# A change to a kernel

A Trainium2 kernel in raw Bass. Each change is traced through the code before it is run; then its result is given, and at the end why.

## The inputs

From the reference program:

~~~python
D_MODEL = 1024
BATCH = 1
SEQ = 512
DEPTH = 1
N_MIXERS = 4
N_HEADS_PER_MIXER = 4
N_HEADS_TOTAL = N_MIXERS * N_HEADS_PER_MIXER
HEAD_DIM = D_MODEL // N_HEADS_TOTAL
GROUP_W = N_HEADS_PER_MIXER * HEAD_DIM
MIX_WIDTH = N_MIXERS * GROUP_W
PROJ_W = 12 * GROUP_W + N_HEADS_PER_MIXER
DIL_PATTERNS = ((128, 1), (512, 4), (2048, 16))
DIFF_DIM = HEAD_DIM // 2
MOBA_BLOCK = 256
MOBA_TOPK = 3
Q_BLOCK = 128
N_BUCKETS = 32
MAX_DISTANCE = 2048
N_BIAS_HEADS = 3 * N_HEADS_PER_MIXER
N_GROUPS = 4
EXPERTS_PER_GROUP = 8
N_EXPERTS = N_GROUPS * EXPERTS_PER_GROUP
TOP_K_INNER = 2
D_EXPERT = D_MODEL // 4
RMS_EPS = 1e-6
NEG_INF = -1e30
kernel_name = "hybrid_dilated_diff_moba_fox_hmoe"
_drawn_inputs = setup_inputs
def setup_inputs(seed: int = 0) -> dict:
    key = jax.random.key(seed)
    ks = jax.random.split(key, 21)
    f32 = jnp.float32
    def nrm(k, shape, scale):
        return jax.random.normal(k, shape, f32) * scale
    return {
        "x": nrm(ks[0], (BATCH, SEQ, D_MODEL), 1.0),
        "rel_bias": nrm(ks[1], (N_BUCKETS, N_BIAS_HEADS), 0.5),
        "ln1": 1.0 + nrm(ks[2], (DEPTH, D_MODEL), 0.02),
        "w_in": nrm(ks[3], (DEPTH, D_MODEL, PROJ_W), D_MODEL ** -0.5),
        "w_out": nrm(ks[4], (DEPTH, MIX_WIDTH, D_MODEL), MIX_WIDTH ** -0.5),
        "lam_q1": nrm(ks[5], (DEPTH, DIFF_DIM), 0.1),
        "lam_k1": nrm(ks[6], (DEPTH, DIFF_DIM), 0.1),
        "lam_q2": nrm(ks[7], (DEPTH, DIFF_DIM), 0.1),
        "lam_k2": nrm(ks[8], (DEPTH, DIFF_DIM), 0.1),
        "subln_g": 1.0 + nrm(ks[9], (DEPTH, HEAD_DIM), 0.02),
        "b_forget": 2.0 + nrm(ks[10], (DEPTH, N_HEADS_PER_MIXER), 0.1),
        "ln2": 1.0 + nrm(ks[11], (DEPTH, D_MODEL), 0.02),
        "w_group": nrm(ks[12], (DEPTH, D_MODEL, N_GROUPS), D_MODEL ** -0.5),
        "b_group": nrm(ks[13], (DEPTH, N_GROUPS), 0.01),
        "w_expert": nrm(ks[14], (DEPTH, D_MODEL, N_EXPERTS), D_MODEL ** -0.5),
        "b_expert": nrm(ks[15], (DEPTH, N_GROUPS, EXPERTS_PER_GROUP), 0.01),
        "w_gate": nrm(ks[16], (DEPTH, N_EXPERTS, D_MODEL, D_EXPERT), D_MODEL ** -0.5),
        "w_up": nrm(ks[17], (DEPTH, N_EXPERTS, D_MODEL, D_EXPERT), D_MODEL ** -0.5),
        "w_down": nrm(ks[18], (DEPTH, N_EXPERTS, D_EXPERT, D_MODEL), D_EXPERT ** -0.5),
        "ln_f": 1.0 + nrm(ks[19], (D_MODEL,), 0.02),
    }
def setup_inputs(seed=0):
    import zlib
    import numpy as np
    out = dict(_drawn_inputs(seed))
    spreads = {}
    factors = {'lam_q2': 4.813,
     'lam_k2': 5.969,
     'subln_g': 3.496,
     'b_forget': 25.424,
     'b_group': 27.539,
     'b_expert': 7.411,
     'ln_f': 8.024,
     'ln2': 2.823}
    for name, (base, spread) in spreads.items():
        noise = np.random.default_rng([zlib.crc32(name.encode()), seed]).standard_normal(out[name].shape)
        drawn = base * np.exp(spread * noise) if base else spread * noise
        out[name] = __import__('jax').numpy.asarray(drawn.astype(out[name].dtype))
    for name, factor in factors.items():
        out[name] = (out[name] * factor).astype(out[name].dtype)
    return out
~~~

## The kernel

This version passes the check below. Parts that the changes do not touch are left out, as marked.

~~~python
import math
from contextlib import ExitStack
import concourse.bass as bass
from concourse import mybir
ALU = mybir.AluOpType
ACT = mybir.ActivationFunctionType
AX = mybir.AxisListType
F32 = mybir.dt.float32
BF16 = mybir.dt.bfloat16
U32 = mybir.dt.uint32
I32 = mybir.dt.int32
P = 128
S = 512
D = 1024
NT = S // P
KC = D // P
HD = 64
H = 4
GW = H * HD
A, B, C, F = range(4)
BUCKETS = 32
SPAN = S + P - 1
NEG = -1e30
EPS = 1e-6
LAMBDA_INIT = 0.8 - 0.6 * math.exp(-0.3 * 0)
NG, EPG = 4, 8
E = NG * EPG
FE = D // 4
FT = FE // P
PLACE = 64.0
EMPTY = 4096.0
CAP = 64
PAIRS = E // 2
SLOT = KC * GW
NSLOT = 12
EARLY = (4, 5)
def plan_front():
    def project(m, groups):
        return [("proj", m, g, s) for g in groups for s in range(KC)]
# ... lines 40 to 50 left out
    for n in range(n_units + 8):
# ... lines 52 to 68 left out
        if 0 <= i < NT:
# ... lines 70 to 80 left out
            elif r == 2:
# ... lines 82 to 85 left out
                between = half(1)[0:5]
            else:
                between = half(1)[5:]
        third = -(-len(between) // 3)
# ... lines 90 to 106 left out
def uses(plan, kinds):
    at, first = 0, {}
    for item in plan:
        if item[0] in kinds:
            key = item[:3] if item[0] in ("proj", "out") else item
            if key not in first:
                first[key] = at
                at += kinds[item[0]]
    return first, at
def hybrid_layer(nc, x, rel_bias, ln1, w_in, w_out, lam_q1, lam_k1, lam_q2, lam_k2, subln_g, b_forget,
# ... lines 117 to 119 left out
    P_AT, P_N = uses(plan, {"table": 2, "proj": 1, "cb": 1, "out": 1, "route": 1,
                            "rank": 1, "slot": 1, "count": 1})
    T_AT, T_N = uses(plan, {"hT": 2, "turn": 1, "oT": 2, "h2T": 2})
    units = [(n // 16, (n // 4) % 4, n % 4) for n in range(16 * 4)]
    t_of, parts = {}, []
    for n, (m, i, h) in enumerate(units):
        for s in range(2 if m == B else 1):
            t_of[(n, s)] = len(parts)
            parts.append((n, s))
    with ExitStack() as ctx:
        def sb(name, shape, dt=F32):
            return ctx.enter_context(nc.sbuf_tensor(name, shape, dt))
        def sem(name):
            return ctx.enter_context(nc.semaphore(name))
        bank = {b: ctx.enter_context(nc.psum_tensor(f"bank_{b}", [P, 512], F32))
# ... lines 135 to 143 left out
        hT = sb("hT", [P, KC, S])
        xo = sb("xo", [P, NT, D])
        qk = sb("qk", [P, 2, 4, S])
        vv = sb("vv", [P, 2, NT, GW])
# ... lines 148 to 156 left out
        before = sb("before", [P, P])
# ... lines 158 to 169 left out
        ms = sb("ms", [P, 4, NT])
        rs = sb("rs", [P, 3, NT])
        negmax = sb("negmax", [P, len(parts)])
        lsum = sb("lsum", [P, len(parts)])
# ... lines 174 to 211 left out
        gain2 = sqh[:, 0:KC]
        lnfb = gb[:, 0, 2:4, :].rearrange("p a b -> p (a b)")
        yrow = hrow
        gate_act, hid, hidT = (sc[:, z, :].rearrange("p (j f) -> p j f", j=2) for z in range(3))
# ... lines 216 to 218 left out
        ybuf = ring[:, 0:4, :].rearrange("p a b -> p (a b)").rearrange("p (i k n) -> p i k n", i=NT, k=2)
        orow = ring[:, 4:6, :].rearrange("p a b -> p (a b)").rearrange("p (i n) -> p i n", i=NT)
        dense_act = qk[:, 0, 0:2, :]
        dense_hid = qk[:, 0, 2:4, :]
        table_d = nc.dram_tensor("table_scratch", (12, SPAN), F32, kind="Internal").ap()
        h2_d = nc.dram_tensor("h2_scratch", (S, D), F32, kind="Internal").ap()
        y_d = nc.dram_tensor("y_scratch", (2 * S, D), F32, kind="Internal").ap()
        s_xin = [sem(f"s_xin{i}") for i in range(NT)]
        s_tabin, s_ln1b, s_small, s_ln2b, s_lnfb = map(sem, ("s_tabin", "s_ln1b", "s_small", "s_ln2b", "s_lnfb"))
        s_win = [sem(f"s_win{i}") for i in range(12)]
        s_wout = [sem(f"s_wout{i}") for i in range(4)]
        s_strip = [sem(f"s_strip{m}") for m in range(3)]
        s_xres = [sem(f"s_xres{i}") for i in range(2)]
        s_tabout = sem("s_tabout")
        s_h2out = [sem(f"s_h2out{i}") for i in range(NT)]
        s_const, s_pool = sem("s_const"), sem("s_pool")
        s_zraw = sem("s_zraw")
        N_SMALL = 11
        s_sq, s_hrow = sem("s_sq"), sem("s_hrow")
        s_pfull, s_pempty = sem("s_pfull"), sem("s_pempty")
        s_tfull, s_tempty = sem("s_tfull"), sem("s_tempty")
        s_score, s_biased, s_exp, s_mix = map(sem, ("s_score", "s_biased", "s_exp", "s_mix"))
        s_pv, s_onorm = sem("s_pv"), sem("s_onorm")
        s_lam, s_lamexp = sem("s_lam"), sem("s_lamexp")
        s_zin, s_zabs, s_zexp, s_zln, s_lf = map(sem, ("s_zin", "s_zabs", "s_zexp", "s_zln", "s_lf"))
        s_x2, s_sq2, s_h2 = map(sem, ("s_x2", "s_sq2", "s_h2"))
        s_pick, s_gexp, s_spread, s_idx, s_dest, s_crowd = map(
            sem, ("s_pick", "s_gexp", "s_spread", "s_idx", "s_dest", "s_crowd"))
        s_top = sem("s_top")
        s_zeros, s_yzero, s_xzero = map(sem, ("s_zeros", "s_yzero", "s_xzero"))
        s_dve = sem("s_dve")
        s_rs1, s_rs2, s_rs3, s_osq, s_ors, s_root = map(sem, ("s_rs1", "s_rs2", "s_rs3", "s_osq", "s_ors", "s_root"))
        s_scaled = sem("s_scaled")
        s_spare = [sem(f"s_spare{z}") for z in range(2)]
        s_dh2, s_dturn, s_dhT = map(sem, ("s_dh2", "s_dturn", "s_dhT"))
        s_wgu = [sem(f"s_wgu{b}") for b in range(4)]
        s_wdn = [sem(f"s_wdn{b}") for b in range(4)]
        s_xg = [sem(f"s_xg{b}") for b in range(2)]
        s_yst = [sem(f"s_yst{b}") for b in range(2)]
        s_mt, s_mx, s_gu, s_silu, s_hid, s_turned, s_hidT, s_down, s_yd, s_ya = map(
            sem, ("s_mt", "s_mx", "s_gu", "s_silu", "s_hid", "s_turned", "s_hidT", "s_down", "s_yd", "s_ya"))
        s_dw, s_dgu, s_dsilu, s_dhid, s_dy, s_dacc, s_dcur = map(
            sem, ("s_dw", "s_dgu", "s_dsilu", "s_dhid", "s_dy", "s_dacc", "s_dcur"))
        s_yg = [sem(f"s_yg{n}") for n in range(2 * NT)]
        s_sum, s_sq3, s_orow, s_out = map(sem, ("s_sum", "s_sq3", "s_orow", "s_out"))
        def landed(eng, item, n=1):
            eng.wait_ge(s_pempty, P_AT[item] + n)
        def turned(eng, item, n=1):
            eng.wait_ge(s_tempty, T_AT[item] + n)
        win_d = w_in[0].rearrange("(p c) n -> p c n", c=KC)
        wout_d = w_out[0].rearrange("(c p) n -> p c n", p=P)
        def expert_chunks(e, b):
            s = 3 * b
            wide = lambda t: ring[:, t, :].rearrange("p (c f) -> p c f", c=KC)
            return ((wide(s), w_gate[0, bass.ds(e, 1)].rearrange("e (p c) f -> p (e c) f", c=KC)),
                    (wide(s + 1), w_up[0, bass.ds(e, 1)].rearrange("e (p c) f -> p (e c) f", c=KC)),
                    (ring[:, s + 2, :].rearrange("p (a n) -> p a n", a=FT),
                     w_down[0, bass.ds(e, 1)].rearrange("e (a p) n -> p (e a) n", p=P)))
        def load_gate_up(eng, e, b, which=(0, 1)):
            for z in which:
                dst, src = expert_chunks(e, b)[z]
                eng.dma_start(dst, src).then_inc(s_wgu[b], 16)
        def load_spare(eng, z, which):
            src = expert_chunks(EARLY[z], 0)[which][1]
            eng.dma_start(spare[z][which], src).then_inc(s_spare[z], 16)
        def load_down(eng, e, b):
            dst, src = expert_chunks(e, b)[2]
            eng.dma_start(dst, src).then_inc(s_wdn[b], 16)
        def gate_up(b):
            return ring[:, 3 * b:3 * b + 2, :].rearrange("p u (c f) -> p c u f", c=KC)
        def down(b):
            return ring[:, 3 * b + 2, :].rearrange("p (a n) -> p a n", a=FT)
        def pair_before(it, j):
            return (it, 0) if j else (it - 1, 1)
        def strip(m):
            return bass.AP(table_d.tensor, m * H * SPAN, [[1, P], [SPAN, H], [1, S]])
        def falling(v):
            return v[:, :, ::-1]
        def lfb_view(h, i):
            n = NT * h + i
            return hrow[:, n // KC, (n % KC) * P:(n % KC + 1) * P]
# ... lines 300 to 302 left out
        def _(sp):
            for i in range(NT):
                sp.dma_start(xo[:, i, :], x[0, i * P:(i + 1) * P, :]).then_inc(s_xin[i], 16)
                if i == 0:
                    sp.dma_start(lnb[:], ln1.to_broadcast([P, D])).then_inc(s_ln1b, 16)
            for g in range(12):
                wide = g == 11
                sp.dma_start(fv if wide else ring[:, g, :].rearrange("p (c n) -> p c n", c=KC),
                             win_d[:, :, g * GW:(g + 1) * GW + H * wide]).then_inc(s_win[g], 16)
                if g == 2:
# ... lines 313 to 338 left out
            sp.wait_ge(s_biased, t_of[(16 * F - 1, 0)] + 1)
            sp.dma_start(lnfb, ln_f.rearrange("(a n) -> a n", a=1).to_broadcast([P, D])).then_inc(s_lnfb, 16)
            for i in range(2):
                sp.dma_start(xres[:, i], x[0, i * P:(i + 1) * P, :]).then_inc(s_xres[i], 16)
# ... lines 343 to 359 left out
            def pair_gate_up(it, j, done):
                sp.wait_ge(s_gu, done)
                for z in range(2):
                    load_gate_up(sp, 4 * it + (2 * j + z), 2 * j + z)
            def pair_down(it, j):
                sp.wait_ge(s_down, 2 * it + (j - 1))
                for z in range(2):
                    load_down(sp, 4 * it + (2 * j + z), (2 * j + z + 2) % 4)
            pair_gate_up(1, 1, 1)
            pair_down(1, 0)
            pair_gate_up(2, 0, 2)
            pair_down(1, 1)
            with sp.Fori(2, E // 4 - 1, 1) as it:
                pair_gate_up(it, 1, 2 * it)
                pair_down(it, 0)
                pair_gate_up(it + 1, 0, 2 * it + 1)
                pair_down(it, 1)
            last_it = E // 4 - 1
            pair_gate_up(last_it, 1, 2 * last_it)
            pair_down(last_it, 0)
            pair_down(last_it, 1)
            sp.wait_ge(s_crowd, 1)
            sp.wait_ge(s_down, PAIRS)
            with sp.register("sp_crowd") as r:
                sp.reg_load(r, crowd[0:1, 0:1])
                with sp.If(sp.snap(r) > CAP):
                    sp.dma_start(h2rows, h2_d.rearrange("(i p) n -> p i n", p=P)).then_inc(s_dh2, 16)
                    with sp.Fori(0, E, 1) as e:
                        sp.wait_ge(s_dcur, e + 1)
                        for dst, src in expert_chunks(e, 0):
                            sp.dma_start(dst, src).then_inc(s_dw, 16)
                    sp.wait_ge(s_dacc, 2 * NT * E)
            for j in range(2):
                sp.wait_ge(s_yst[j], 16 * (PAIRS // 2))
            for i in range(NT):
                for k in range(2):
                    r0 = k * S + i * P
                    sp.dma_start(ybuf[:, i, k], y_d[r0:r0 + P, :]).then_inc(s_yg[2 * i + k], 16)
            for i in range(NT):
                sp.wait_ge(s_orow, i + 1)
                sp.dma_start(out[0, i * P:(i + 1) * P, :], orow[:, i, :]).then_inc(s_out, 16)
            sp.wait_ge(s_out, 16 * NT)
        @block.gpsimd
        def _(pool):
            for tile, value in blank:
                pool.memset(tile[:], value).then_inc(s_pool, 1)
            pool.iota(iota_e[:], [[1, E]], base=0, channel_multiplier=0,
                      allow_small_or_imprecise_dtypes=True).then_inc(s_const, 1)
            pool.iota(iota_p[:], [[1, E]], base=-int(PLACE), channel_multiplier=0,
                      allow_small_or_imprecise_dtypes=True).then_inc(s_const, 1)
            pool.iota(iota_s[:], [[1, CAP]], base=1, channel_multiplier=0,
                      allow_small_or_imprecise_dtypes=True).then_inc(s_const, 1)
            pool.iota(token[:, :, 0], [[0, NT]], base=0, channel_multiplier=1,
                      allow_small_or_imprecise_dtypes=True).then_inc(s_const, 1)
            pool.memset(token[:, :, 1], 1.0).then_inc(s_const, 1)
            pool.wait_ge(s_pool, len(blank))
            for tile, op, fill, base, step, cm in (
                    (ident, ALU.not_equal, 1.0, 0, -1, 1),
                    (upto, ALU.is_ge, 0.0, 0, 1, -1), (before, ALU.is_gt, 0.0, 0, 1, -1),
                    (future, ALU.is_ge, NEG, P - 1, -1, -1)):
                pool.affine_select(out=tile[:], in_=tile[:], compare_op=op, fill=fill, base=base,
                                   pattern=[[step, tile.shape[1]]], channel_multiplier=cm).then_inc(s_const, 1)
            roots = [0]
            def inverse_root(dst, src, scale):
                n = src.shape[1]
                tmp = rtmp[:, roots[0], 0:n]
                roots[0] += 1
                pool.tensor_scalar(tmp, src, scale, EPS, ALU.mult, ALU.add).then_inc(s_root, 1)
                pool.wait_ge(s_root, roots[0])
                return pool.tensor_tensor(dst, tmp, power[:, 0:n], ALU.pow)
            for item in plan:
                kind = item[0]
                if kind == "ln1":
                    i = item[1]
                    pool.wait_ge(s_sq, i + 1)
                    inverse_root(rs[:, 0, i:i + 1], ms[:, 0, i:i + 1], 1.0).then_inc(s_rs1, 1)
                    if i == NT - 1:
                        pool.memset(zeros, 0.0).then_inc(s_zeros, 1)
                elif kind == "ln2":
                    i = item[1]
                    pool.wait_ge(s_sq2, i + 1)
                    inverse_root(rs[:, 1, i:i + 1], ms[:, 1, i:i + 1], 1.0).then_inc(s_rs2, 1)
                elif kind == "onorm" and item[1] // 4 == B:
                    pool.wait_ge(s_osq, item[1] - 4 * B + 1)
                    inverse_root(onrm[:, 1, :], onrm[:, 0, :], 1.0 / HD).then_inc(s_ors, 1)
            pool.wait_ge(s_score, len(parts))
            pool.memset(xg, 0.0).then_inc(s_xzero, 1)
            def gather(pair):
                pool.indirect_dma_start(out=xg[:, pair % 2], out_offset=None, in_=h2_d[:, :],
                                        in_offset=bass.IndirectOffsetOnAxis(ap=idx[:, pair:pair + 1], axis=0),
                                        bounds_check=S - 1, oob_is_err=False).then_inc(s_xg[pair % 2], 16)
            pool.wait_ge(s_xzero, 1)
            pool.wait_ge(s_idx, 1)
            for i in range(NT):
                pool.wait_ge(s_h2out[i], 16)
            gather(0)
            gather(1)
            pool.wait_ge(s_dest, 1)
            pool.wait_ge(s_yzero, 16)
            for pair in range(PAIRS + 1):
                if pair + 2 < PAIRS:
                    pool.wait_ge(s_mt, 2 * pair + 2)
                    gather(pair + 2)
                if pair:
                    y = pair - 1
                    pool.wait_ge(s_yd, y + 1)
                    pool.wait_ge(s_ya, y + 1)
                    pool.indirect_dma_start(out=y_d[:, :], in_=yrow[:, y % 2, :], in_offset=None,
                                            out_offset=bass.IndirectOffsetOnAxis(ap=dest[:, y:y + 1], axis=0),
                                            bounds_check=2 * S - 1, oob_is_err=False).then_inc(s_yst[y % 2], 16)
            for i in range(NT):
                pool.wait_ge(s_sq3, i + 1)
                inverse_root(rs[:, 2, i:i + 1], ms[:, 2, i:i + 1], 1.0).then_inc(s_rs3, 1)
                if i < NT - 1:
                    pool.wait_ge(s_rs3, i + 1)
                    pool.wait_ge(s_lnfb, 16)
                    pool.tensor_scalar(orow[:, i, :], xo[:, i, :], rs[:, 2, i:i + 1], None, ALU.mult).then_inc(s_scaled, 1)
                    pool.wait_ge(s_scaled, i + 1)
                    pool.tensor_tensor(orow[:, i, :], orow[:, i, :], lnfb, ALU.mult).then_inc(s_orow, 1)
        @block.scalar
        def _(act):
            act.dma_start(onehot_rows, bucket_rows).then_inc(s_tabin, 16)
            act.dma_start(relb[0:BUCKETS, :], rel_bias).then_inc(s_tabin, 16)
            act.dma_start(relb[BUCKETS:BUCKETS + 2, :], bias_cols).then_inc(s_tabin, 16)
            def copy_out(k, dst, src):
                act.wait_ge(s_tfull, k + 1)
                act.activation(dst, src, ACT.Copy).then_inc(s_tempty, 1)
            act.wait_ge(s_pool, len(blank))
            act.activation(lcur[:, 0:1], power[:, 0:1], ACT.Square)
            for item in plan:
                kind = item[0]
                if item == ("proj", A, 0, 0):
                    for z, v in enumerate((lam_q1, lam_k1, lam_q2, lam_k2)):
                        act.dma_start(lamv[:, z, :], v.to_broadcast([P, HD // 2])).then_inc(s_small, 16)
                    act.dma_start(subg[:], subln_g.to_broadcast([P, HD])).then_inc(s_small, 16)
                    act.dma_start(bf[:], b_forget.to_broadcast([P, H])).then_inc(s_small, 16)
                    act.dma_start(wr[:, :, 0:NG], w_group[0].rearrange("(c p) n -> p c n", p=P)).then_inc(s_small, 16)
                    act.dma_start(wr[:, :, NG:], w_expert[0].rearrange("(c p) n -> p c n", p=P)).then_inc(s_small, 16)
                    act.dma_start(gain2, ln2[0].rearrange("(c p) -> p c", p=P),
                                  allow_slow_non_contiguous=True).then_inc(s_small, 16)
                    act.dma_start(rb[:, 0:NG], b_group.to_broadcast([P, NG])).then_inc(s_small, 16)
                    act.dma_start(rb[:, NG:], b_expert[0:1].rearrange("a g e -> a (g e)").to_broadcast([P, E])).then_inc(s_small, 16)
                if kind == "ln1":
                    i = item[1]
                    act.wait_ge(s_xin[i], 16)
                    if i:
                        act.wait_ge(s_sq, i)
                    act.activation(junk[:], xo[:, i, :], ACT.Square, scale=1.0 / 32,
                                   accum_out=ms[:, 0, i:i + 1]).then_inc(s_sq, 1)
                elif kind in ("hT", "h2T"):
# ... lines 510 to 512 left out
                    for z in range(2):
                        k = T_AT[item] + z
                        dst = hT[:, 4 * z:4 * z + 4, i * P:(i + 1) * P] if kind == "hT" else x2T[:, i % 2, 4 * z:4 * z + 4, :]
                        copy_out(k, dst, tbank[k % 2][:].rearrange("p (c t) -> p c t", c=4))
                elif kind == "score":
# ... lines 518 to 521 left out
                    m, i, h = units[n]
                    for s in range(2 if m == B else 1):
                        t = t_of[(n, s)]
                        e = sc[:, t % 4, 0:(i + 1) * P]
                        act.wait_ge(s_biased, t + 1)
                        act.activation(e, e, ACT.Exp, bias=negmax[:, t:t + 1], scale=-1.0,
                                       accum_out=lsum[:, t:t + 1]).then_inc(s_exp, 1)
                elif kind == "turn":
# ... lines 530 to 535 left out
                elif kind == "z":
                    act.wait_ge(s_zin, 1)
                    act.activation(zt[:, 1, :], zt[:, 0, :], ACT.Abs).then_inc(s_zabs, 1)
                    act.wait_ge(s_zabs, 1)
                    act.activation(zt[:, 2, :], zt[:, 1, :], ACT.Exp, scale=-1.0).then_inc(s_zexp, 1)
                    act.wait_ge(s_zexp, 1)
                    act.activation(zt[:, 3, :], zt[:, 2, :], ACT.Ln, bias=1.0).then_inc(s_zln, 1)
# ... lines 543 to 549 left out
                elif kind == "ln2":
# ... lines 551 to 554 left out
                    if i:
                        act.wait_ge(s_sq2, i)
                    act.activation(junk[:], xo[:, i, :], ACT.Square, scale=1.0 / 32,
                                   accum_out=ms[:, 1, i:i + 1]).then_inc(s_sq2, 1)
                elif kind == "weights":
                    i = item[1]
                    act.wait_ge(s_top, i + 1)
                    act.activation(gexp[:, i, :], logit[:, i, 0:NG], ACT.Exp, bias=picks[:, i, 3:4],
                                   accum_out=gsc[:, i, 0:1]).then_inc(s_gexp, 1)
                    act.activation(gsc[:, i, 1:2], picks[:, i, 1:2], ACT.Exp, scale=-1.0,
                                   bias=picks[:, i, 2:3]).then_inc(s_gexp, 1)
            def rows_to_chunks(q, j):
                for z in range(2):
                    act.wait_ge(s_mt, 2 * q + (z + 1))
                    act.activation(xgT[:, 8 * j + 4 * z:8 * j + 4 * z + 4, :],
                                   tbank[z][:].rearrange("p (c t) -> p c t", c=4), ACT.Copy).then_inc(s_mx, 1)
            def rows_out(it, j, first=False):
                q = 2 * it + j
                act.wait_ge(s_down, q + 1)
                if not first:
                    act.wait_ge(s_yst[j], 16 * it)
                act.activation(yrow[:, j, 512:1024], (pbank, obank)[j][1][:], ACT.Copy).then_inc(s_ya, 1)
            def pair_steps(it, j, before_first=False, last=False):
                q = 2 * it + j
                act.wait_ge(s_gu, q + 1)
                act.activation(gate_act[:, j, :], sbank[j][:, 0:FE], ACT.Silu).then_inc(s_silu, 1)
                if not last:
                    rows_to_chunks(q + 1, (j + 1) % 2)
                rows_out(*pair_before(it, j), first=before_first)
# ... lines 584 to 586 left out
            rows_to_chunks(1, 1)
            pair_steps(0, 1, before_first=True)
            pair_steps(1, 0, before_first=True)
            pair_steps(1, 1)
            with act.Fori(2, E // 4 - 1, 1) as it:
                for j in range(2):
                    pair_steps(it, j)
            last_it = E // 4 - 1
            pair_steps(last_it, 0)
            pair_steps(last_it, 1, last=True)
            rows_out(last_it, 1)
            act.wait_ge(s_crowd, 1)
            with act.register("act_crowd") as r:
                act.reg_load(r, crowd[0:1, 0:1])
                with act.If(act.snap(r) > CAP):
                    for n in range(2 * NT):
                        i, z = divmod(n, 2)
                        act.wait_ge(s_dturn, n + 1)
                        act.activation(hT[:, 4 * z:4 * z + 4, i * P:(i + 1) * P],
                                       tbank[z][:].rearrange("p (c t) -> p c t", c=4), ACT.Copy).then_inc(s_dhT, 1)
                    with act.Fori(0, E, 1) as e:
                        for a in range(FT):
                            act.wait_ge(s_dgu, FT * e + (a + 1))
                            act.activation(dense_act[:, a, :], pbank[0][:], ACT.Silu).then_inc(s_dsilu, 1)
            for i in range(NT):
                act.wait_ge(s_sum, 2 * i + 2)
                if i:
                    act.wait_ge(s_sq3, i)
                act.activation(junk[:], xo[:, i, :], ACT.Square, scale=1.0 / 32,
                               accum_out=ms[:, 2, i:i + 1]).then_inc(s_sq3, 1)
        @block.tensor
        def _(pe):
            def open_p(k):
                if k >= 2:
                    pe.wait_ge(s_pempty, k - 1)
                return pbank[k % 2]
            def open_t(k):
                if k >= 2:
                    pe.wait_ge(s_tempty, k - 1)
                return tbank[k % 2]
            def turn8(item, src):
                for z in range(2):
                    k = T_AT[item] + z
                    t = open_t(k)
                    for c in range(4):
                        last = pe.transpose(t[:, c * P:(c + 1) * P], src[:, (4 * z + c) * P:(4 * z + c + 1) * P], ident[:])
                    last.then_inc(s_tfull, 1)
            for item in plan:
                kind = item[0]
                if kind == "table":
                    pe.wait_ge(s_const, 9)
                    pe.wait_ge(s_tabin, 48)
                    k = P_AT[item]
                    for z, (a, b) in enumerate(((0, 512), (512, SPAN))):
                        pe.matmul(open_p(k + z)[0:12, 0:b - a], relb[:], onehot_rows[:, a:b],
                                  start=True, stop=True).then_inc(s_pfull, 1)
                elif kind == "hT":
                    i = item[1]
                    pe.wait_ge(s_hrow, i + 1)
                    turn8(item, hrow[:, i % 2, :])
                elif kind == "proj":
# ... lines 648 to 654 left out
                    w = ring[:, chunk, :].rearrange("p (c n) -> p c n", c=KC)
                    o = pbank[k % 2] if step else open_p(k)
                    if g < 4:
                        last = pe.matmul(o[:], w[:, step, (g % 2) * P:(g % 2 + 1) * P], hT[:, step, :],
                                         start=(step == 0), stop=(step == KC - 1))
                    elif m == F:
                        last = pe.matmul(o[:, 0:GW + H], hT[:, step, (g - 4) * P:(g - 3) * P], fv[:, step, :],
                                         start=(step == 0), stop=(step == KC - 1))
                    else:
                        i, c0 = divmod(2 * step, KC)
                        t0 = (2 * (g - 4) + i) * P
# ... lines 666 to 678 left out
                elif kind == "score" and (units[item[1]][0] == B or item[1] % 2 == 0):
# ... lines 680 to 686 left out
                    if t >= 2:
                        pe.wait_ge(s_biased, t)
                    kd = HD // 2 if m == B else HD
                    for z in range(2):
                        r0 = (h % 2) * HD + z * kd if m == B else z * HD
                        q = qk[r0:r0 + kd, m % 2, h // 2, i * P:(i + 1) * P]
                        k = qk[r0:r0 + kd, m % 2, 2 + h // 2, 0:nk]
# ... lines 694 to 700 left out
                elif kind == "turn":
# ... lines 702 to 705 left out
                    if m == B:
                        pe.wait_ge(s_mix, n - 16 * B + 1)
                    else:
                        pe.wait_ge(s_exp, t + 1)
                    o = open_t(k)
# ... lines 711 to 713 left out
                elif kind == "pv":
# ... lines 715 to 717 left out
                    if h == 0:
                        if n // 4 >= 2:
                            pe.wait_ge(s_onorm, n // 4 - 1)
                        landed(pe, ("proj", m, 4 + (i if m == F else i // 2)))
                    o = obank[(n // 4) % 2]
                    for b in range(i + 1):
# ... lines 724 to 726 left out
                elif kind == "oT":
                    i = item[1]
                    pe.wait_ge(s_onorm, 4 * F + i + 1)
                    turn8(item, xo[:, i, :])
                elif kind == "out":
                    i, z, c = item[1:]
                    k = P_AT[item[:3]]
                    if z == 0 and c % 4 == 0:
                        turned(pe, ("oT", i), 1 + c // 4)
                        if i == 0 and c == 0:
                            for j in range(4):
                                pe.wait_ge(s_wout[j], 16)
                    o = pbank[k % 2] if c else open_p(k)
                    last = pe.matmul(o[:], oT[:, c, :], wout[:, c, z * 512:(z + 1) * 512],
                                     start=(c == 0), stop=(c == KC - 1))
                    if c == KC - 1:
                        last.then_inc(s_pfull, 1)
                elif kind == "h2T":
                    i = item[1]
                    landed(pe, ("out", i, 1))
                    turn8(item, xo[:, i, :])
                elif kind == "route":
                    i = item[1]
# ... lines 750 to 756 left out
                elif kind in ("rank", "count"):
                    i = item[1] if kind == "rank" else NT
                    o = open_p(P_AT[item])
                    for z in range(min(i, NT - 1) + 1):
                        pe.wait_ge(s_pick, z + 1)
                        own = kind == "rank" and z == i
                        last = pe.matmul(o[:, 0:E], before[:] if own else upto[:, P:2 * P], mem[:, z, :],
                                         start=(z == 0), stop=(z == min(i, NT - 1)))
                    last.then_inc(s_pfull, 1)
# ... lines 766 to 773 left out
            def turn_rows(q, j, first):
                for z in range(2):
                    if not first:
                        pe.wait_ge(s_mx, 2 * q + (z - 1))
                    for c in range(4):
                        last = pe.transpose(tbank[z][:, c * P:(c + 1) * P],
                                            xg[:, j, (4 * z + c) * P:(4 * z + c + 1) * P], ident[:])
                    last.then_inc(s_mt, 1)
            half_of = lambda v, z: v[z * CAP:(z + 1) * CAP, :]
            def gate_up_products(it, j, first=False, early=False):
                q = 2 * it + j
                wide = [(2 * j + z + 2 * first) % 4 for z in range(2)]
                for z, b in enumerate(wide):
                    if early:
                        pe.wait_ge(s_spare[z], 32)
                    else:
                        pe.wait_ge(s_wgu[b], 32 * it + (32 if first or j == 1 else 0))
                if not first:
                    pe.wait_ge(s_hidT, 2 * it + (j - 1))
                for c in range(KC):
                    if c == 0:
                        pe.wait_ge(s_mx, 2 * q + (2 if early else 1))
                    elif c == KC // 2 and not early:
                        pe.wait_ge(s_mx, 2 * q + 2)
                    for z, b in enumerate(wide):
                        x_of = lambda c: xgT[:, 8 * j + c, z * CAP:(z + 1) * CAP]
                        if early:
                            u = 2 * c // KC
                            for c2 in ((2 * c) % KC, (2 * c + 1) % KC):
                                last = pe.matmul(half_of(sbank[j], z)[:, u * FE:(u + 1) * FE], x_of(c2),
                                                 spare[z][u][:, c2, :], start=(c2 == 0), stop=(c2 == KC - 1))
                        else:
                            last = pe.matmul(half_of(sbank[j], z), x_of(c), gate_up(b)[:, c, :, :],
                                             start=(c == 0), stop=(c == KC - 1))
                last.then_inc(s_gu, 1)
            def turn_hidden(it, j):
                pe.wait_ge(s_hid, 2 * it + j + 1)
                for a in range(FT):
                    last = pe.transpose(sbank[j][:, a * P:(a + 1) * P], hid[:, j, a * P:(a + 1) * P], ident[:])
                last.then_inc(s_turned, 1)
# ... lines 814 to 831 left out
            def next_rows(it, j):
                pe.wait_ge(s_xg[(j + 1) % 2], 16 * (it + j) + 16)
                turn_rows(2 * it + j + 1, (j + 1) % 2, False)
            def pair_steps(it, j, first=False, early=False, before_first=False, last_pair=False):
                gate_up_products(it, j, first, early)
                turn_hidden(*pair_before(it, j))
                if not last_pair:
                    next_rows(it, j)
                down_products(*pair_before(it, j), first=before_first)
# ... lines 841 to 897 left out
        def _(dve):
            steps = [0]
            def link(ins):
                steps[0] += 1
                ins.then_inc(s_dve, 1)
                dve.wait_ge(s_dve, steps[0])
            def permuted(row):
                return row.rearrange("p (c j) -> p j c", c=KC)
            def normalise(dst, src, r):
                return dve.scalar_tensor_tensor(out=permuted(dst), in0=src.rearrange("p (j c) -> p j c", c=KC),
                                                scalar=r, in1=lnb[:].rearrange("p (j c) -> p j c", c=KC),
                                                op0=ALU.mult, op1=ALU.mult)
            def take(k):
                dve.wait_ge(s_pfull, k + 1)
                return pbank[k % 2]
            def first_max(v, n, top, onehot, i):
                link(dve.tensor_reduce(top, v, AX.X, ALU.max))
                link(dve.scalar_tensor_tensor(out=pick[:, 2, 0:n], in0=v, scalar=top, in1=iota_p[:, 0:n],
                                              op0=ALU.is_equal, op1=ALU.mult))
                link(dve.tensor_reduce(picks[:, i, 0:1], pick[:, 2, 0:n], AX.X, ALU.min))
                if onehot is not None:
                    link(dve.tensor_scalar(onehot, pick[:, 2, 0:n], picks[:, i, 0:1], None, ALU.is_equal))
# ... lines 920 to 937 left out
            for item in plan:
# ... lines 939 to 943 left out
                elif kind == "ln1":
# ... lines 945 to 950 left out
                    dve.wait_ge(s_xin[i], 16)
                    normalise(hrow[:, i % 2, :], xo[:, i, :], rs[:, 0, i:i + 1]).then_inc(s_hrow, 1)
                elif kind == "proj" and item[3] == KC - 1:
                    m, g = item[1:3]
# ... lines 955 to 982 left out
                elif kind == "cb":
                    h = item[1]
                    if h == 0:
                        dve.wait_ge(s_biased, t_of[(16 * C - 1, 1)] + 1)
                    dve.tensor_scalar(gb[:, 1, h, :], take(P_AT[item])[:], -1.0, None, ALU.mult).then_inc(s_pempty, 1)
                elif kind == "score":
                    n = item[1]
# ... lines 990 to 998 left out
                    if n == 16 * A + 1:
                        dve.wait_ge(s_lamexp, 1)
                        link(dve.tensor_tensor(lams[:, 4:5], lams[:, 2:3], lams[:, 3:4], ALU.subtract))
                        link(dve.tensor_scalar(lams[:, 5:6], lams[:, 4:5], LAMBDA_INIT, -1.0, ALU.add, ALU.mult))
                        link(dve.tensor_scalar(subg[:], subg[:], 1.0 - LAMBDA_INIT, None, ALU.mult))
                    if n % 16 == 0 and m != F:
                        dve.wait_ge(s_strip[m], 16)
                    if i == 0 and m == F:
                        landed(dve, ("cb", h))
                    for s in range(2 if m == B else 1):
                        t = t_of[(n, s)]
                        bias = gb[:, m % 2, h, (0 if m == F else S - nk):(nk if m == F else S)]
                        if t >= 4:
                            dve.wait_ge(s_tfull, T_AT[("turn", parts[t - 4][0])] + 1)
# ... lines 1013 to 1027 left out
                elif kind == "onorm":
# ... lines 1029 to 1032 left out
                    o = obank[g4 % 2][:, 0:GW].rearrange("p (h n) -> p h n", h=H)
                    dst = xo[:, i, m * GW:(m + 1) * GW].rearrange("p (h n) -> p h n", h=H)
                    wide = lambda v: v.unsqueeze(2).to_broadcast([P, H, HD])
                    if m != B:
                        link(dve.reciprocal(linv[:, t:t + H], lsum[:, t:t + H]))
                        dve.tensor_tensor(dst, o, wide(linv[:, t:t + H]), ALU.mult).then_inc(s_onorm, 1)
                    else:
                        l1 = linv[:, t:t + 2 * H].rearrange("p (h s) -> p h s", s=2)[:, :, 0]
                        dve.tensor_tensor(dst, o, wide(l1), ALU.mult).then_inc(s_onorm, 1)
# ... lines 1042 to 1049 left out
                elif kind == "out" and item[3] == KC - 1:
                    i, z = item[1:3]
                    dve.wait_ge(s_xres[i % 2], 16 * (i // 2 + 1))
                    o = take(P_AT[item[:3]])
                    dve.tensor_tensor(xo[:, i, z * 512:(z + 1) * 512], o[:], xres[:, i % 2, z * 512:(z + 1) * 512],
                                      ALU.add).then_inc(s_pempty, 1)
                elif kind == "norm2":
# ... lines 1057 to 1061 left out
                    dve.wait_ge(s_rs2, i + 1)
                    normalise(hrow[:, i % 2, :], xo[:, i, :], rs[:, 1, i:i + 1]).then_inc(s_h2, 1)
                elif kind == "route":
                    i = item[1]
                    dve.wait_ge(s_rs2, i + 1)
                    o = take(P_AT[item])
                    dve.scalar_tensor_tensor(out=logit[:, i, :], in0=o[:, 0:NG + E], scalar=rs[:, 1, i:i + 1],
                                             in1=rb[:], op0=ALU.mult, op1=ALU.add).then_inc(s_pempty, 1)
                    landed(dve, item)
                elif kind == "pick":
                    i = item[1]
                    g, e = logit[:, i, 0:NG], logit[:, i, NG:]
                    top, v1, v2 = pick[:, 3, 8:9], picks[:, i, 1:2], picks[:, i, 2:3]
                    first_max(g, NG, top, None, i)
                    link(dve.tensor_scalar(pick[:, 3, 0:NG], pick[:, 2, 0:NG], picks[:, i, 0:1], NEG,
                                           ALU.not_equal, ALU.mult))
# ... lines 1078 to 1084 left out
                    dve.tensor_tensor(mem[:, i, :], oh[:, i, 0, :], oh[:, i, 1, :], ALU.add).then_inc(s_pick, 1)
                    link(dve.tensor_scalar(token[:, i, 2:3], picks[:, i, 0:1], PLACE, None, ALU.add))
                    dve.tensor_scalar(picks[:, i, 3:4], top, -1.0, None, ALU.mult).then_inc(s_top, 1)
                elif kind == "rank":
                    i = item[1]
# ... lines 1090 to 1108 left out
                elif kind == "slots":
# ... lines 1110 to 1112 left out
                    link(dve.scalar_tensor_tensor(out=slotn[:, 0, :], in0=taken, scalar=-EMPTY, in1=row,
                                                  op0=ALU.mult, op1=ALU.add))
                    dve.tensor_scalar(idx[:], slotn[:, 0, :], EMPTY, None, ALU.add).then_inc(s_idx, 1)
                    lower = upto[:, CAP - 1:CAP]
                    link(dve.scalar_tensor_tensor(out=slotn[:, 1, :], in0=second, scalar=lower, in1=iota_e[:, 1::2],
                                                  op0=ALU.add, op1=ALU.is_equal))
                    link(dve.scalar_tensor_tensor(out=slotn[:, 2, :], in0=slotn[:, 1, :], scalar=float(S),
                                                  in1=slotn[:, 0, :], op0=ALU.mult, op1=ALU.add))
                    dve.tensor_scalar(dest[:], slotn[:, 2, :], EMPTY, None, ALU.add).then_inc(s_dest, 1)
                elif kind == "count":
                    o = take(P_AT[item])
# ... lines 1124 to 1128 left out
            def hidden(it, j):
                dve.wait_ge(s_silu, 2 * it + j + 1)
                dve.tensor_tensor(hid[:, j, :], gate_act[:, j, :], sbank[j][:, FE:2 * FE], ALU.mult).then_inc(s_hid, 1)
            def hidden_turned(it, j):
                dve.wait_ge(s_turned, 2 * it + j + 1)
                dve.tensor_copy(hidT[:, j, :], sbank[j][:, 0:FE]).then_inc(s_hidT, 1)
            def rows_out(it, j, first=False):
                dve.wait_ge(s_down, 2 * it + j + 1)
                if first and j == 0:
                    for i in range(NT):
                        dve.wait_ge(s_h2out[i], 16)
                if not first:
                    dve.wait_ge(s_yst[j], 16 * it)
                dve.tensor_copy(yrow[:, j, 0:512], (pbank, obank)[j][0][:]).then_inc(s_yd, 1)
            def pair_steps(it, j, before_first=False):
                hidden_turned(*pair_before(it, j))
                hidden(it, j)
                rows_out(*pair_before(it, j), first=before_first)
# ... lines 1147 to 1153 left out
                    pair_steps(it, j)
            last_it = E // 4 - 1
            hidden_turned(last_it, 1)
            rows_out(last_it, 1)
            dve.wait_ge(s_crowd, 1)
            with dve.register("dve_crowd") as r:
                dve.reg_load(r, crowd[0:1, 0:1])
                with dve.If(dve.snap(r) > CAP):
                    with dve.Fori(0, E, 1) as e:
                        dve.tensor_copy(lcur[:], late[:, :, bass.ds(e, 1)].rearrange("p i e -> p (i e)")).then_inc(s_dcur, 1)
                        dve.wait_ge(s_dcur, e + 1)
                        for a in range(FT):
                            dve.wait_ge(s_dsilu, FT * e + (a + 1))
                            dve.tensor_tensor(dense_hid[:, a, :], dense_act[:, a, :], pbank[1][:], ALU.mult).then_inc(s_dhid, 1)
                        for i in range(NT):
                            for half in range(2):
                                dve.wait_ge(s_dy, 2 * NT * e + (2 * i + half + 1))
                                x2 = xo[:, i, half * 512:(half + 1) * 512]
                                dve.scalar_tensor_tensor(out=x2, in0=obank[half][:], scalar=lcur[:, i:i + 1], in1=x2,
                                                         op0=ALU.mult, op1=ALU.add).then_inc(s_dacc, 1)
                        dve.wait_ge(s_dacc, 2 * NT * e + 2 * NT)
            dve.wait_ge(s_lnfb, 16)
            for i in range(NT):
                for k in range(2):
                    dve.wait_ge(s_yg[2 * i + k], 16)
                    dve.scalar_tensor_tensor(out=xo[:, i, :], in0=ybuf[:, i, k, :], scalar=comb[:, i, k:k + 1],
                                             in1=xo[:, i, :], op0=ALU.mult, op1=ALU.add).then_inc(s_sum, 1)
                    dve.wait_ge(s_sum, 2 * i + k + 1)
            dve.wait_ge(s_rs3, NT)
            dve.scalar_tensor_tensor(out=orow[:, NT - 1, :], in0=xo[:, NT - 1, :], scalar=rs[:, 2, NT - 1:NT],
                                     in1=lnfb, op0=ALU.mult, op1=ALU.mult).then_inc(s_orow, 1)
def bucket_tables():
    import numpy as np
    dist = S - 1 - np.arange(SPAN)
    d = np.maximum(dist, 0)
    exact = BUCKETS // 2
    large = exact + (np.log(np.maximum(d, 1) / exact) / math.log(2048 / exact) * (BUCKETS - exact)).astype(np.int32)
    bucket = np.where(d < exact, d, np.minimum(large, BUCKETS - 1))
    rows = np.zeros((BUCKETS + 2, SPAN), np.float32)
    past = dist >= 0
    rows[bucket[past], np.nonzero(past)[0]] = 1.0
    held = sum(((d % dil == 0) & (d <= window)).astype(int) for window, dil in ((128, 1), (512, 4), (2048, 16)))
    rows[BUCKETS, past] = np.where(held > 0, np.log(np.maximum(held, 1)), NEG)[past]
    rows[BUCKETS + 1, ~past] = NEG
    cols = np.zeros((2, 12), np.float32)
    cols[0, 0:H] = 1.0
    cols[1, :] = 1.0
    return rows, cols
_INS = ["x", "rel_bias", "ln1", "w_in", "w_out", "lam_q1", "lam_k1", "lam_q2", "lam_k2", "subln_g", "b_forget",
        "ln2", "w_group", "b_group", "w_expert", "b_expert", "w_gate", "w_up", "w_down", "ln_f"]
def kernel(**inputs):
    import numpy as _np
    import concourse.bacc as _bacc
    from concourse import mybir as _mybir
    from concourse.bass_utils import run_bass_kernel_spmd as _run
    nc = _bacc.Bacc("TRN2", target_bir_lowering=False, num_devices=1)
    arrays, args = {}, []
    host = {name: _np.ascontiguousarray(inputs[name]) for name in _INS}
    host["bucket_rows"], host["bias_cols"] = bucket_tables()
    for name, a in host.items():
        arrays[f"in_{name}_dram"] = a
        args.append(nc.dram_tensor(f"in_{name}_dram", a.shape, _mybir.dt.from_np(a.dtype), kind="ExternalInput").ap())
    args.append(nc.dram_tensor("out_0_dram", (1, S, D), F32, kind="ExternalOutput").ap())
# ... lines 1217 to 1220 left out
~~~

## The check

Each version is built for the chip and then run in the instruction-level simulator with its race detector on. The run must end, and the outputs must be finite and agree with the reference within bounds. A version can fail by a data race, a semaphore race, a deadlock, NaN or inf, wrong values, a read of memory that it has not written, or a refusal by the build. The simulator fills memory that was never written with NaN and refuses most reads of bytes that still belong to an earlier tile.

## Change 1, to the kernel above

~~~diff
--- before.py
+++ after.py
@@ -470,12 +470,11 @@
             for i in range(NT):
                 pool.wait_ge(s_sq3, i + 1)
                 inverse_root(rs[:, 2, i:i + 1], ms[:, 2, i:i + 1], 1.0).then_inc(s_rs3, 1)
-                if i < NT - 1:
-                    pool.wait_ge(s_rs3, i + 1)
-                    pool.wait_ge(s_lnfb, 16)
-                    pool.tensor_scalar(orow[:, i, :], xo[:, i, :], rs[:, 2, i:i + 1], None, ALU.mult).then_inc(s_scaled, 1)
-                    pool.wait_ge(s_scaled, i + 1)
-                    pool.tensor_tensor(orow[:, i, :], orow[:, i, :], lnfb, ALU.mult).then_inc(s_orow, 1)
+                if i:
+                    if i == 1:
+                        pool.wait_ge(s_lnfb, 16)
+                    pool.wait_ge(s_scaled, i)
+                    pool.tensor_tensor(orow[:, i - 1, :], orow[:, i - 1, :], lnfb, ALU.mult).then_inc(s_orow, 1)
         @block.scalar
         def _(act):
             act.dma_start(onehot_rows, bucket_rows).then_inc(s_tabin, 16)
@@ -614,6 +613,9 @@
                     act.wait_ge(s_sq3, i)
                 act.activation(junk[:], xo[:, i, :], ACT.Square, scale=1.0 / 32,
                                accum_out=ms[:, 2, i:i + 1]).then_inc(s_sq3, 1)
+                if i:
+                    act.wait_ge(s_rs3, i)
+                    act.activation(orow[:, i - 1, :], xo[:, i - 1, :], ACT.Copy, scale=rs[:, 2, i - 1:i]).then_inc(s_scaled, 1)
         @block.tensor
         def _(pe):
             def open_p(k):
~~~

### Trace

1. The diff by hunk.
 - Hunk 1 (gpsimd tail loop): removes the waits on `s_rs3` and on `s_lnfb` for each `i < NT - 1`, and the `tensor_scalar` into `orow[:, i, :]`. It adds, for `i` from 1, a wait on `s_scaled` at `i` and an in-place multiply of `orow[:, i - 1, :]` by `lnfb` that increments `s_orow`; `s_lnfb` is awaited at `i == 1`.
 - Hunk 2 (scalar tail loop): adds, for `i` from 1, a wait on `s_rs3` at `i` and a Copy activation of `xo[:, i - 1, :]`, scaled by `rs[:, 2, i - 1:i]`, into `orow[:, i - 1, :]`, incrementing `s_scaled`.

2. Coverage of rows, with NT = 4. ACT scales rows 0, 1, 2 at i = 1, 2, 3. Pool multiplies rows 0, 1, 2 at i = 1, 2, 3. The unchanged DVE tail writes row `NT - 1` = 3 in one instruction. Each row gets the factor `rs` once and `lnfb` once, so the arithmetic is complete.

3. Is the new ACT operand legal? `scale=rs[:, 2, i - 1:i]` is a [P, 1] SBUF operand. The Trainium skill's page "ScalarE: Activation LUTs" says that scale may be a per-partition pointer operand and that copy is filler in every table set. Input and output are fp32 in SBUF, 1024 elements wide. The Pool multiply takes three SBUF operands. Nothing here reaches PSUM.

4. Could the new cross waits deadlock?
 - Pool i = 0: waits `s_sq3` 1, brings `s_rs3` to 1, no further wait.
 - ACT i = 1: `s_sq3` reaches 2, then it waits `s_rs3` 1, met by Pool i = 0; `s_scaled` becomes 1.
 - Pool i = 1: waits `s_sq3` 2, brings `s_rs3` to 2 before it waits `s_scaled` 1; ACT i = 1 supplies that.
 - ACT i = 2: waits `s_rs3` 2, already issued ahead of Pool's `s_scaled` wait.
 - Pool i = 3: brings `s_rs3` to 4, then waits `s_scaled` 3; ACT i = 3 needs only `s_rs3` 3.
 Every wait points backwards, so this tail ends.

5. Does ACT read finished data? `act.wait_ge(s_sum, 2 * i + 2)` at trip i implies that `xo[:, i - 1]` got both DVE additions, and DVE's remaining `xo` writes go to later rows. `rs[:, 2, i - 1]` is the output of the `pow` that carries `s_rs3`, and `act.wait_ge(s_rs3, i)` covers it. Only Pool increments `s_rs3`.

6. Is `orow` free when ACT first writes it? `orow` is `ring[:, 4:6, :]`, which held expert weights for b = 1. ACT has passed `s_sum`, which needs `s_yg`, issued by SP after `sp.wait_ge(s_down, PAIRS)`. The last weight reads are therefore over. The dense branch loads `expert_chunks(e, 0)`, slots 0 to 2, and `h2rows`, slots 3 and 4, and `ybuf` is slots 0 to 3. Of these only `h2rows` overlaps `orow`, in slot 4, and ACT waits on `s_dturn` for the transposes that read it.

7. Is the in-place multiply ordered? `pool.wait_ge(s_scaled, i)` waits for the completion of ACT's i-th scaled copy, which is row i - 1. Only ACT now increments `s_scaled`. The removed `s_rs3` wait on Pool belonged to Pool's own scaling, which has gone. `s_lnfb` is awaited once, before the first `lnfb` read at i = 1, and later trips follow it in program order. These accesses are covered.

8. What of `s_orow`? It has two incrementing engines: Pool for rows 0, 1, 2, and DVE for row 3. SP consumes it as a count that names rows: `sp.wait_ge(s_orow, i + 1)` then stores `orow[:, i, :]`. That is sound only if Pool's third increment precedes DVE's. What orders DVE? Its only guard in the tail is `dve.wait_ge(s_rs3, NT)`, i.e. 4.

9. Before the change, Pool trip 2 issued the row 2 multiply, with its `s_orow` increment, and then trip 3 issued the two root instructions whose second brings `s_rs3` to 4. The row 2 increment thus stood ahead of the event that releases DVE.
 The edit reverses this. Trip 3 now runs:
 `inverse_root(rs[:, 2, i:i + 1], ...).then_inc(s_rs3, 1)` to 4,
 then `pool.wait_ge(s_scaled, 3)`,
 then the multiply on `orow[:, 2, :]` with `then_inc(s_orow, 1)`.
 The release of DVE comes first, and row 2 is still unfinished.

10. Values at that moment. Pool trips 1 and 2 have issued rows 0 and 1, worth `s_orow` = 2. With `s_rs3` = 4, DVE may write row 3 and add one, and Pool may write row 2 and add one. Does anything make DVE wait for Pool's row 2? DVE waits on `s_yg`, `s_sum`, `s_lnfb` and `s_rs3` only; none is incremented by, or after, that multiply. Is there an edge the other way? Pool trip 3 waits on `s_sq3` and `s_scaled`, neither following DVE's last instruction. The two increments are unordered.

11. The consequence: `sp.wait_ge(s_orow, 3)` for i = 2 can be met by rows 0 and 1 plus DVE's row 3. SP then starts the store of `orow[:, 2, :]` while Pool is still multiplying it, or before. Likely timing favours that bad order: the GPSIMD page puts a two-input fp32 op on Pool at about half VectorE's rate, so DVE's 1024 elements can finish before Pool's 1024, which may also wait for ACT's scaled copy. The store would also conflict with the Pool write, a data race on `orow` row 2.

12. Remaining places. SP's first two waits, at 1 and 2: DVE needs `s_rs3` at 4, and Pool's trip 3 follows the issue of rows 0 and 1, so those counts keep their meaning. The wait at 4 needs all increments and is sound. `junk` is rewritten only after `act.wait_ge(s_sq3, i)`, as before. The lines left out do not sit in these tails.

13. Weighing. The values and the other waits hold. The fault is certain in the ordering: two engines raise `s_orow` unordered, and the wait at 3 can be met by either. The premature read of row 2 follows only after that wait has been satisfied wrongly, so the data race is its consequence. The forecast is a failure as a semaphore race on `s_orow`, with a data race on `orow[:, 2, :]` as the next most likely report.

Verdict before the run: it fails with a semaphore race (chance of passing: 4 in 100).

### Result

The version failed with a semaphore race.

~~~text
SemaphoreRace: SP (I-265) waits for semaphore $222 s_orow >= 3, which can be met by Pool (I-513) (incremented it to 3) and also by DVE (I-4166) (incremented it to 4): on hardware the wait may pass after either.
~~~

## Trying a fix

Steps 8 to 11 found this fault: SP (I-265) is the `s_orow` wait at 3 for row 2, Pool (I-513) the row 2 multiply, and DVE (I-4166) the row 3 write. DVE needs an edge after Pool's third increment, so a wait for `NT - 1` is added there.

~~~diff
--- before.py
+++ after.py
@@ -1183,4 +1183,5 @@
                     dve.wait_ge(s_sum, 2 * i + k + 1)
             dve.wait_ge(s_rs3, NT)
+            dve.wait_ge(s_orow, NT - 1)
             dve.scalar_tensor_tensor(out=orow[:, NT - 1, :], in0=xo[:, NT - 1, :], scalar=rs[:, 2, NT - 1:NT],
                                      in1=lnfb, op0=ALU.mult, op1=ALU.mult).then_inc(s_orow, 1)
~~~

Only Pool can supply the three increments that DVE now awaits, because DVE's own follows the wait. Counts 1 to 3 therefore name rows 0 to 2, and 4 names row 3. The new wait cannot close a cycle: Pool's third multiply needs ACT's third scaled copy, which needs `s_rs3` 3 and `s_sum` 8, and both precede DVE's wait. A fault hidden behind the first message remains the small risk. Chance of passing: 95 in 100.

The patched version passed the check.

The pass agrees that the edge into DVE closes the reported pair and that the new wait ends; the patched version was not run on a chip. The patch cures the fault, since 3 in `s_orow` now always includes Pool's row 2. It gives up the overlap of DVE's row 3 write with Pool's row 2 multiply. A semaphore of its own for DVE's row, awaited by SP for that row, would keep it.

## Why change 1 failed

An increment that a wait did not count is safe when it is ordered after that wait, or after the increments that the wait counted. DVE's increment was neither with respect to SP's wait for row 2. The rule comes from how at-least waits are checked.

Before the change, Pool's row 2 multiply was issued ahead of the root that released DVE.

A chip could be harmed too (not run): the code lets SP store row 2 before Pool has finished it.

The trace in hindsight. The forecast was right, with the right cause. Steps 9 and 10 decided it, and they hold. Step 8 calls the `s_rs3` wait DVE's only guard in the tail, but DVE also waits on `s_yg`, `s_sum` and `s_lnfb`, as step 10 lists; none of these follows Pool's row 2 multiply. Step 11 expected DVE to finish first, but the message shows Pool raising `s_orow` to 3 and DVE raising it to 4. The race lies in the missing order, not in the order that this run took.

The result settles that the pair is unordered. The data race on `orow[:, 2, :]` in step 11 was not reported. The patched version does not have it, because `s_orow` at 3 now needs Pool's third multiply. That version keeps the Pool and ACT tails, so its pass agrees with steps 3 to 7 in the simulator. Steps 8 to 11 needed no left-out line; step 6 takes `s_down` to be raised after the last weight reads, and its increment is in lines left out.

To carry over. When two engines raise one semaphore and a change moves an increment or the event that releases one of them, check every wait on that semaphore. Where each increment is 1, as here, each increment that an at-least wait does not count must be ordered after the wait or after the increments that it counts.
